# A change to a kernel

A Trainium2 kernel in raw Bass. Each change is traced through the code before it is run; then its result is given, and at the end why.

## The inputs

From the reference program:

~~~python
D_MODEL = 1024
BATCH = 1
SEQ = 1024
DEPTH = 1
DEC_BATCH = 8
DEC_SEQ = 4
PAST_LEN = 1024
PAGE_SIZE = 128
HEAD_DIM = 64
A_HEADS = 8
A_KV_HEADS = 2
A_GROUP = A_HEADS // A_KV_HEADS
IDX_HEADS = 8
IDX_DIM = 64
TOPK_MAX = 256
B_HEADS = 4
N_GROUPS = 3
DILATED_GROUPS = ((128, 1), (512, 4), (2048, 16))
MEM_TOKENS = 256
MEM_HEADS = 4
D_FF = ((8 * D_MODEL // 3 + 255) // 256) * 256
ROPE_THETA = 10000.0
RMS_EPS = 1e-6
BLOCK_Q = 128
A_Q = A_HEADS * HEAD_DIM
A_KV = A_KV_HEADS * HEAD_DIM
IDX_Q = IDX_HEADS * IDX_DIM
B_W = B_HEADS * HEAD_DIM
MEM_W = MEM_HEADS * HEAD_DIM
IN_SPLITS = (A_Q, A_KV, A_KV, IDX_Q, IDX_DIM, IDX_HEADS) + (B_W,) * (3 * N_GROUPS) + (D_MODEL, D_MODEL)
D_IN = sum(IN_SPLITS)
SPLIT_OFFSETS = tuple(int(c) for c in np.cumsum(IN_SPLITS)[:-1])
ATTN_SCALE = HEAD_DIM ** -0.5
IDX_SCALE = (IDX_HEADS * IDX_DIM) ** -0.5
kernel_name = "hybrid_dsa_dilated_gated_decoder_step"
~~~

The reference program's inputs, by name, type and shape:

~~~text
x_prompt: float32 [1, 1024, 1024]
x_sample: float32 [8, 4, 1024]
mem_prompt: float32 [1, 256, 1024]
cache_attn_kv: float32 [1, 80, 128, 2, 2, 64]
cache_idx_k: float32 [1, 80, 128, 64]
cache_win1_kv: float32 [1, 8, 128, 2, 4, 64]
cache_win2_kv: float32 [1, 8, 512, 2, 4, 64]
cache_win3_kv: float32 [1, 8, 1024, 2, 4, 64]
cache_mem_kv: float32 [1, 8, 256, 2, 4, 64]
page_table: int32 [8, 8]
g_mix: float32 [1, 1024]
w_in: float32 [1, 1024, 5704]
w_br_a: float32 [1, 512, 1024]
w_br_b: float32 [1, 256, 1024]
w_out: float32 [1, 1024, 1024]
g_mem: float32 [1, 1024]
w_mem_q: float32 [1, 1024, 256]
w_mem_kv: float32 [1, 1024, 512]
w_mem_o: float32 [1, 256, 1024]
g_ffn: float32 [1, 1024]
w_ffn_in: float32 [1, 1024, 5632]
w_ffn_out: float32 [1, 2816, 1024]
g_final: float32 [1024]
~~~

## The kernel

This version passes the check below. Parts that the changes do not touch are left out, as marked.

~~~python
import numpy as np
import concourse.bass as bass
from concourse import mybir
from contextlib import ExitStack
F32 = mybir.dt.float32
F32R = mybir.dt.float32r
I32 = mybir.dt.int32
ALU = mybir.AluOpType
ACT = mybir.ActivationFunctionType
AX = mybir.AxisListType.X
P = 128
D = 1024
KC = D // P
SEQ = 1024
NT = SEQ // P
DB, DS = 8, 4
# ... lines 17 to 23 left out
HD = 64
AH, AKV = 8, 2
IH = 8
BH = 4
# ... lines 28 to 34 left out
ATT_SCALE = HD ** -0.5
# ... lines 36 to 55 left out
FIRST_STEP = [min(s for s, st in enumerate(STEPS) if st[0] == n) for n in range(len(COLS))] + [len(STEPS)]
# ... lines 57 to 60 left out
PAGES_AT = {SAMPLE_FROM + 2 * b: b for b in range(DB + 1)}
SUM_AT = SAMPLE_FROM + 2 * DB + 2
EARLY = 8
GATE_FROM = FIRST_STEP[len(PROJ)]
WIN_UNITS = [(g, b) for g in range(3) for b in range(DB)]
# ... lines 66 to 83 left out
def constants():
# ... lines 85 to 88 left out
    pos = np.concatenate([np.arange(SEQ), PAST + np.tile(np.arange(DS), DB)]).astype(np.float32)
# ... lines 90 to 106 left out
    c["head_mask"] = np.concatenate([(row[:, None] % AH // 4 == np.arange(AKV)[None]), (row[:, None] % BH == np.arange(BH)[None])],
# ... lines 108 to 118 left out
    def sb(name, shape, dt=F32):
        return ctx.enter_context(nc.sbuf_tensor(name, shape, dt))
# ... lines 121 to 123 left out
    def sem(name):
        handles.append(nc.alloc_semaphore(name))
        return handles[-1]
    ctx.callback(lambda: (nc.clear_and_free_semaphores(handles), nc.all_engine_barrier()))
    return sb, ps, sem
def project_and_select(nc, d, sel, spare):
    ctx = ExitStack()
    with ctx:
        sb, ps, sem = alloc(nc, ctx)
        n_all = [sb(f"n_{x}", [P, KC * T + TP - T], F32R) for x in ("hi", "lo")]
# ... lines 134 to 151 left out
        pages = sb("pages", [1, DB * NPG], I32)
# ... lines 153 to 170 left out
        hmask = flat_rope[:, 1024:1024 + AKV + BH]
# ... lines 172 to 311 left out
        with nc.Block() as block:
            @block.sync
            def _(sp):
# ... lines 315 to 329 left out
                def load_near(u):
                    g, b = WIN_UNITS[u]
                    if u == 0:
                        sp.wait_ge(s_ssum, 3)
                        sp.wait_ge(s_sdot, DB)
# ... lines 335 to 345 left out
                def load_new():
                    sp.wait_ge(s_rot, FIRST_STEP[len(PROJ)])
                    sp.wait_ge(s_kpt, DB)
# ... lines 349 to 394 left out
                for s in range(FIRST_STEP[NIDX], len(STEPS)):
                    n, i, third = STEPS[s]
                    k = s - FIRST_STEP[n]
                    if s - 1 in PAGES_AT and 2 <= PAGES_AT[s - 1] + 2 < DB:
# ... lines 399 to 413 left out
            def _(act):
# ... lines 415 to 524 left out
                def exp_near():
                    act.wait_ge(s_soft, 1)
                    for g in range(3):
                        c, w = P * g, WIN_KEYS[g]
                        act.activation(probs[:, c:c + w], probs[:, c:c + w], ACT.Exp, scale=-1.0, bias=st[:, 2, g:g + 1], accum_out=st[:, 3, g:g + 1])
                        c = 384 + NS * g
                        e = act.activation(probs[:, c:c + NS], probs[:, c:c + NS], ACT.Exp, scale=-1.0, bias=st[:, 2, g:g + 1], accum_out=st[:, 4, g:g + 1])
                    e.then_inc(s_e, 1)
                    act.wait_ge(s_diff, 1)
                    act.activation(st[:, 6, :], st[:, 5, :], ACT.Exp).then_inc(s_w, 1)
# ... lines 535 to 543 left out
                for s in range(FIRST_STEP[NIDX], len(STEPS)):
# ... lines 545 to 562 left out
                    if s in PAGES_AT:
                        b = PAGES_AT[s]
                        if b < DB:
# ... lines 566 to 593 left out
            def _(pool):
                def split_lo(n, j):
# ... lines 596 to 598 left out
                    pool.tensor_tensor(w_lo[:, n % 2, 4 * j:4 * j + 4, 0:w], w_raw[:, f % RAW, :, 0:w],
                                       w_hi[:, n % 2, 4 * j:4 * j + 4, 0:w].bitcast(F32), ALU.subtract).then_inc(s_wlo, 1)
# ... lines 601 to 666 left out
            def _(dve):
# ... lines 668 to 682 left out
                def lo_norm(i):
                    r0, r = rows(i)
                    dve.wait_ge(s_nhi, i + 1)
                    for u in range(2):
                        a = dve.tensor_tensor(n_lo[:, 4 * u:4 * u + 4, r0:r0 + r],
                                              big[:, i % 2, 512 * u:512 * u + 512].rearrange("p (k c) -> p k c", c=P)[:, :, 0:r],
                                              n_hi[:, 4 * u:4 * u + 4, r0:r0 + r].bitcast(F32), ALU.subtract)
# ... lines 690 to 721 left out
                def best(group, rnd):
                    arrays = [(NS, SEL_OFF["s"], NKS) if key == "s" else (P, SEL_OFF[key], (key + 1) * P) for key in group]
                    for u, (r, o, n) in enumerate(arrays):
# ... lines 725 to 727 left out
                    for u, (r, o, n) in enumerate(arrays):
# ... lines 729 to 754 left out
                for u, (g, b) in enumerate(WIN_UNITS):
# ... lines 756 to 760 left out
                    if u == 6:
                        dve.wait_ge(s_new, 16 * 11)
                        for h in range(BH):
                            q = dve.tensor_scalar(q_exp[:, :, h, :], q_near_row[:, :, :], hmask[:, AKV + h:AKV + h + 1], None, ALU.mult)
                        q.then_inc(s_qexp, 1)
                dve.wait_ge(s_lt, 1)
                for g in range(3):
                    c, w = P * g, WIN_KEYS[g]
                    dve.tensor_tensor_reduce(out=probs[:, c:c + w], in0=pt[:, 0, c:c + w], in1=win[:, c:c + w], scale=-ATT_SCALE, scalar=3.0e38,
                                             op0=ALU.add, op1=ALU.min, accum_out=st[:, 0, g:g + 1])
                    c = 384 + NS * g
                    t = dve.tensor_tensor_reduce(out=probs[:, c:c + NS], in0=pt[:, 0, c:c + NS], in1=win[:, c:c + NS], scale=-ATT_SCALE,
# ... lines 773 to 777 left out
                dve.tensor_tensor(st[:, 5, :], st[:, 7, 0:1].broadcast_to([P, 3]), st[:, 2, :], ALU.subtract).then_inc(s_diff, 1)
# ... lines 779 to 792 left out
            def _(pe):
# ... lines 794 to 802 left out
                def project(s):
# ... lines 804 to 813 left out
                    if third is None:
                        out = pz[:, s % 2, 0:w]
                        for k in range(KC):
                            for p, (a, b) in enumerate(((0, w_hi), (1, w_hi), (0, w_lo))):
                                m = pe.matmul(out, tokens(a, k, i), b[:, n % 2, k, 0:w],
                                              start=(k == 0 and p == 0), stop=(k == KC - 1 and p == 2))
                    else:
                        out = pz[:, s % 2, 0:THIRD]
                        for k in range(KC):
                            for p, (a, b) in enumerate(((w_hi, n_hi), (w_hi, n_lo), (w_lo, n_hi))):
# ... lines 824 to 850 left out
                def dot_pair(p):
# ... lines 852 to 856 left out
                    for c in range(0, n, 512):
                        w = min(512, n - c)
                        for e in range(2):
                            lo = e * HD
                            m = pe.matmul(big[:, e, c:c + w], qi_t[lo:lo + HD, hp, (i - 2) * P:(i - 1) * P],
                                          ki_t[lo:lo + HD, c:c + w], start=True, stop=True)
# ... lines 863 to 886 left out
                def dot_new():
                    pe.wait_ge(s_kptev, DB)
# ... lines 889 to 943 left out
                for s in range(FIRST_STEP[NIDX], len(STEPS)):
# ... lines 945 to 951 left out
                    if s in PAGES_AT:
                        b = PAGES_AT[s]
                        if b < DB:
# ... lines 955 to 986 left out
def attend_window(nc, d, m_in, w_raw):
    ctx = ExitStack()
    with ctx:
        sb, ps, sem = alloc(nc, ctx)
# ... lines 991 to 997 left out
        p_s = ps("p_s", [P, 2, 1024])
        p_t = ps("p_t", [P, 2, 512])
        p_o = ps("p_o", [P, 512])
# ... lines 1001 to 1008 left out
        s_exp = sem("w_exp")
# ... lines 1010 to 1012 left out
        s_pv = sem("w_pv")
# ... lines 1014 to 1025 left out
        with nc.Block() as block:
            @block.sync
            def _(sp):
                sp.dma_start(ident[:, :], d["ident"]).then_inc(s_const, 16)
                sp.dma_start(masks[:, :], d["att_mask"]).then_inc(s_const, 16)
                for j in range(NB_J):
                    g, u = B_JOBS[j]
                    if j >= BR:
                        sp.wait_ge(s_pv, j - BR + 2)
# ... lines 1035 to 1042 left out
            def _(act):
# ... lines 1044 to 1048 left out
                def exp(j):
                    act.wait_ge(s_sm, j + 1)
                    u, w = j % 3, width(j) // BH
                    for h in range(BH):
                        e = act.activation(probs[:, u, h * w:(h + 1) * w], probs[:, u, h * w:(h + 1) * w], ACT.Exp, scale=-1.0,
                                           bias=ob_row[:, j % OR, 256 + h:257 + h], accum_out=ob_row[:, j % OR, 260 + h:261 + h])
                    e.then_inc(s_exp, 1)
                def take_probs(j):
                    act.wait_ge(s_pt, j + 1)
                    if j >= 2:
                        act.wait_ge(s_pv, j - 1)
                    act.activation(probs_t[:, j % 2, 0:512], p_t[:, 0, 0:512], ACT.Copy).then_inc(s_ptA, 1)
                def take_block(j):
                    g, u = B_JOBS[j]
                    act.wait_ge(s_pv, j + 1)
                    act.activation(ob_row[:, j % OR, 0:256], p_o[:, 0:256], ACT.Copy).then_inc(s_oev, 1)
                    act.wait_ge(s_oev, j + 1)
                    act.wait_ge(s_exp, j + 1)
# ... lines 1067 to 1078 left out
            def _(dve):
                def soft(j):
# ... lines 1081 to 1089 left out
                    for h in range(BH):
                        c = h % 2 * 512 + h // 2 * w
                        t = dve.tensor_tensor_reduce(out=probs[:, u, h * w:(h + 1) * w], in0=p_s[:, j % 2, c:c + w],
                                                     in1=masks[:, m0:m0 + w], scale=-ATT_SCALE, scalar=3.0e38,
                                                     op0=ALU.add, op1=ALU.min, accum_out=ob_row[:, j % OR, 256 + h:257 + h])
                    t.then_inc(s_sm, 1)
                def take_probs(j):
# ... lines 1097 to 1100 left out
                    if j >= 2:
                        dve.wait_ge(s_pv, j - 1)
# ... lines 1103 to 1110 left out
            def _(pe):
# ... lines 1112 to 1118 left out
                def logits(j):
# ... lines 1120 to 1124 left out
                    for h in range(BH):
                        lo = (h % 2) * HD
                        c = h % 2 * 512 + h // 2 * P * len(blocks)
                        for kb in blocks:
                            m = pe.matmul(p_s[:, j % 2, c:c + P], qk_t[lo:lo + HD, j % 3, h // 2, :], qk_t[lo:lo + HD, kb, 2 + h // 2, :],
# ... lines 1130 to 1132 left out
                def turn_probs(j):
                    pe.wait_ge(s_exp, j + 1)
# ... lines 1135 to 1141 left out
                def values(j):
# ... lines 1143 to 1150 left out
                    for h in range(BH):
                        for n, v in enumerate(slots):
                            m = pe.matmul(p_o[:, h * HD:(h + 1) * HD], probs_t[:, j % 2, c * P:(c + 1) * P],
                                          b_row[:, v, 512 + h * HD:512 + (h + 1) * HD], start=(n == 0), stop=(n == len(slots) - 1))
                            c += 1
                    m.then_inc(s_pv, 1)
# ... lines 1157 to 1166 left out
UNITS = [(i, g, c) for i in range(NT) for g in range(AKV) for c in range(i + 1)]
NU = len(UNITS)
UNITS_TO = [sum(1 for u in UNITS if u[0] < i) for i in range(NT + 1)]
MAXES = [(i, h, c) for i in range(NT) for h in range(AH) for c in range((i + 4) // 4)]
MAX_AT = {m: x for x, m in enumerate(MAXES)}
AUX = [[] for _ in range(NU + 6)]
def fill_aux():
# ... lines 1174 to 1177 left out
    for i in range(NT):
# ... lines 1179 to 1185 left out
        a, b = UNITS_TO[i], UNITS_TO[i + 1]
        span = max(1, b - a - 1)
        for x, job in enumerate(jobs):
            AUX[a + min(b - a - 1, x * span // len(jobs))].append(job)
    for n in range(2 * NT):
        done = UNITS_TO[n // 2] + (n % 2 + 1) * (n // 2 + 1) - 1
        AUX[done + 3].append(("t", n // 2, n % 2))
        AUX[done + 4].append(("o", n // 2, n % 2))
    return first
FIRST_AUX = fill_aux()
TURN_KINDS_A = ("tri", "q", "k", "b", "o")
TURN_KINDS_D = ("q", "k", "n", "t", "o")
TURN_ORDER = [t for jobs in [FIRST_AUX] + AUX for t in jobs if t[0] != "max"]
TURN_AT = {t: n for n, t in enumerate(TURN_ORDER)}
TAKEN_A = [sum(t[0] in TURN_KINDS_A for t in TURN_ORDER[:n + 1]) for n in range(len(TURN_ORDER))]
TAKEN_D = [sum(t[0] in TURN_KINDS_D for t in TURN_ORDER[:n + 1]) for n in range(len(TURN_ORDER))]
def attend_sparse(nc, d, sel, oa, kv_pages):
    ctx = ExitStack()
    with ctx:
        sb, ps, sem = alloc(nc, ctx)
        ident = sb("ident_a", [P, P])
        ident_r = sb("ident_ar", [P, P], F32R)
        cur = sb("cur_a", [P, P])
        first = sb("first_a", [P, 2 * P])
# ... lines 1210 to 1222 stand in the diff
        o_t = sb("o_t", [P, 2, 512])
        o_row = sb("o_row", [P, 2, 256])
        rden = sb("rden_a", [P, 2, 4])
        pages = sb("pages2", [1, DB * NPG], I32)
        p_s = ps("pa_s", [P, 2, 512])
        p_o = ps("pa_o", [P, 2, 512])
        p_m = ps("pa_m", [P, 2, 512])
# ... lines 1230 to 1238 left out
        s_v = [sem(f"a_v{u}") for u in range(2)]
        s_turn = sem("a_turn")
        s_tA = sem("a_tA")
        s_tD = sem("a_tD")
        s_qm = sem("a_qm")
        s_mx = sem("a_mx")
        s_mxD = sem("a_mxD")
# ... lines 1246 to 1251 stand in the diff
        def masked(i, c):
            return i in SEL_TILES or c == i
        def last_of(n):
            return UNITS_TO[n // 2] + (n % 2 + 1) * (n // 2 + 1) - 1
        def ready_A(i):
            return max(TAKEN_A[TURN_AT[t]] for t in TURN_ORDER if t[1] <= i and t[0] in ("tri", "q", "k", "b"))
        def ready_D(i):
            return max(TAKEN_D[TURN_AT[t]] for t in TURN_ORDER if t[1] <= i and t[0] in ("q", "k", "n"))
        with nc.Block() as block:
            @block.sync
            def _(sp):
                def load_tile(i):
                    if i >= 2:
                        sp.wait_ge(s_turn, TURN_AT[("k", i - 2, 0)] + 1)
                    rows = d["z_a"][i * P:(i + 1) * P, :]
                    queries = rows[:, 0:512].rearrange("p (h e) -> p h e", h=AH)
                    keys = rows[:, 512:640].rearrange("p (g e) -> p g e", g=AKV)
                    for c in range(2):
                        sp.dma_start(a_q[:, i % 2, :, c, :], queries).then_inc(s_row[i % 2], 16)
                        sp.dma_start(a_k[:, i % 2, :, c, :], keys).then_inc(s_row[i % 2], 16)
                    sp.dma_start(v_ext[:, i, :, 0:HD], rows[:, 640:768].rearrange("p (g e) -> p g e", g=AKV)).then_inc(s_v[i % 2], 16)
                def load_page(q):
                    pg = sp.value_load(pages[0:1, q:q + 1], min_val=0, max_val=d["n_phys"] - 1)
                    sp.dma_start(kv_pages[:, q // NPG, q % NPG, :], d["cache_attn_kv"][bass.ds(pg, 1), :, :].rearrange("a p c -> (a p) c")).then_inc(s_kv, 16)
# ... lines 1276 to 1287 left out
            def _(act):
                def take(t):
# ... lines 1290 to 1297 left out
                    elif kind == "q":
                        if i >= 3:
                            act.wait_ge(s_sc, UNITS_TO[i - 2])
# ... lines 1301 to 1304 left out
                    elif kind == "b":
                        if i >= 4:
                            act.wait_ge(s_sc, UNITS_TO[i - 1])
                        w = min(4, i + 1 - 4 * c)
                        out, src = bias_t[:, i % 2, 4 * c:4 * c + w, :], src[:, 0:w, :]
                    else:
                        out, src = oa[0][:, 2 * c:2 * c + 2, i * P:(i + 1) * P], src[:, 0:2, :]
# ... lines 1312 to 1320 stand in the diff
                        act.wait_ge(s_turn, TURN_AT[("t", n // 2 - 1, n % 2)] + 1)
                    act.activation(o_t[0:HD + 1, n % 2, :], p_o[0:HD + 1, n % 2, :], ACT.Copy).then_inc(s_oT, 1)
                act.wait_ge(s_const, 32)
                act.activation(ident_r[:, :], ident[:, :], ACT.Copy).then_inc(s_idr, 1)
                for t in FIRST_AUX:
                    take(t)
                for k in range(len(AUX)):
                    if k < NU:
                        exp(k)
                    for t in AUX[k]:
                        take(t)
                    if 0 <= k - 2 < NU:
                        i, g, c = UNITS[k - 2]
                        if c == i:
                            take_out(2 * i + g)
            @block.gpsimd
            def _(pool):
                def copy_hi(i, g):
                    pool.wait_ge(s_tA, TAKEN_A[TURN_AT[("q", i, g)]])
# ... lines 1340 to 1362 stand in the diff
                done = [0]
                def take(t):
                    kind, i, c = t
                    n = TURN_AT[t]
                    if kind not in TURN_KINDS_D:
                        return
                    dve.wait_ge(s_turn, n + 1)
# ... lines 1370 to 1385 left out
                    if kind == "q":
                        lo = q_st[HD:P, i % 3, 4 * c:4 * c + 4, :]
                        dve.tensor_tensor(lo, src[HD:P, :, :], lo.bitcast(F32), ALU.subtract).then_inc(s_tD, 1)
                    elif kind == "k":
                        x = slice(i * P, (i + 1) * P)
                        dve.tensor_tensor(k_lo[0:HD, :, x], src[0:HD, 0:2, :], k_hi[0:HD, :, x].bitcast(F32), ALU.subtract).then_inc(s_tD, 1)
                    else:
                        x = slice(i * P, (i + 1) * P)
                        dve.tensor_tensor(oa[1][:, 2 * c:2 * c + 2, x], src[:, 0:2, :], oa[0][:, 2 * c:2 * c + 2, x].bitcast(F32),
                                          ALU.subtract).then_inc(s_tD, 1)
                def row_max(i, h):
                    n = (i + 1) * P
                    for c in range((i + 4) // 4):
# ... lines 1399 to 1403 left out
                        dve.tensor_tensor_reduce(out=unused[:, x % 2, 0:w], in0=p_m[:, x % 2, 0:w], in1=bias, scale=-1.0, scalar=3.0e38,
# ... lines 1405 to 1414 left out
                for jobs in [FIRST_AUX] + AUX:
# ... lines 1416 to 1421 left out
            def _(pe):
                def turn(t):
# ... lines 1424 to 1436 left out
                    elif kind == "k":
                        for g in range(AKV):
# ... lines 1439 to 1468 left out
                def scores(k):
                    i, g, c = UNITS[k]
                    if k == UNITS_TO[i]:
# ... lines 1472 to 1474 left out
                    if k >= 2:
                        pe.wait_ge(s_exp, k - 1)
                    out = p_s[:, k % 2, :]
                    x = slice(c * P, (c + 1) * P)
                    m = pe.matmul(out, k_hi[:, g, x], q_st[:, i % 3, 4 * g:4 * g + 4, :], start=True, stop=False)
                    m = pe.matmul(out, k_lo[0:HD + AH, g, x], q_m[0:HD + AH, i % 3, 4 * g:4 * g + 4, :], start=False, stop=not masked(i, c))
                    if masked(i, c):
                        mask = bias_t[:, i % 2, c, :] if i in SEL_TILES else tri_t[:, :]
                        m = pe.matmul(out, ident_r[:, :], mask.unsqueeze(1).broadcast_to([P, 4, P]), start=False, stop=True)
                    m.then_inc(s_sc, 1)
# ... lines 1485 to 1498 stand in the diff
                pe.wait_ge(s_first, 1)
                for t in FIRST_AUX:
                    if t[0] == "max":
                        maxes(t[1], t[2])
                    else:
                        turn(t)
                for k in range(len(AUX)):
                    if k < NU:
                        scores(k)
                    for t in AUX[k]:
# ... lines 1509 to 1512 left out
                    if 0 <= k - 2 < NU:
                        values(k - 2)
def attend_sample_a(nc, d, sel, oa, ob, kv_pages, spare):
    ctx = ExitStack()
    with ctx:
        sb, ps, sem = alloc(nc, ctx)
        ident = sb("ident3", [P, P])
        hmask = sb("hmask3", [P, AKV + BH])
        row_exp = sb("row_exp3", [NS, 2, P])
        cb = sb("cb", [P, 3, NT, OBW])
        low = sb("low", [P, NT, 2, BH])
# ... lines 1524 to 1534 left out
        kv_late = sb("kv_late", [P, DB - PAGED, NPG, 2 * P])
        pages = sb("pages3", [1, DB * NPG], I32)
# ... lines 1537 to 1542 left out
        p_s = ps("p_s3", [P, 2, 512])
        p_n = ps("p_n3", [P, 512])
        p_o = ps("p_o3", [P, 512])
# ... lines 1546 to 1549 left out
        s_kv = [sem(f"b_kv{b}") for b in range(DB - PAGED)]
# ... lines 1551 to 1566 left out
        s_exp = sem("b_exp")
        s_pt = sem("b_pt")
        s_ptev = sem("b_ptev")
        s_pv = sem("b_pv")
# ... lines 1571 to 1577 left out
        with nc.Block() as block:
            @block.sync
            def _(sp):
# ... lines 1581 to 1592 left out
                for q in range(PAGED * NPG, DB * NPG):
# ... lines 1594 to 1603 left out
            def _(act):
                act.activation(ob[0][:, :, SEQ:T], spare[:, 0:2 * NS].rearrange("p (c r) -> p c r", c=2), ACT.Copy).then_inc(s_obs, 1)
                act.wait_ge(s_diff, 1)
                act.activation(ex[:, :, :, :], ex[:, :, :, :], ACT.Exp).then_inc(s_ex, 1)
# ... lines 1608 to 1610 left out
                for b in range(DB):
# ... lines 1612 to 1615 left out
                    if b % 4 == 3:
                        u = b // 4
                        act.wait_ge(s_sm, u + 1)
                        act.activation(probs[:, 0:NKS], probs[:, 0:NKS], ACT.Exp, scale=-1.0, bias=st[:, u, 0:1],
                                       accum_out=st[:, u, 1:2]).then_inc(s_exp, 1)
# ... lines 1621 to 1635 left out
            def _(dve):
# ... lines 1637 to 1643 left out
                for u in range(2):
                    for g in range(AKV):
# ... lines 1646 to 1649 left out
                chain(dve.tensor_tensor(low[:, :, 0, :], nm[0], nm[1], ALU.min))
                chain(dve.tensor_tensor(low[:, :, 1, :], low[:, :, 0, :], nm[2], ALU.min))
                for g in range(3):
                    t = dve.tensor_tensor(ex[:, g, :, :], low[:, :, 1, :], nm[g], ALU.subtract)
# ... lines 1654 to 1664 left out
                def soft(u):
# ... lines 1666 to 1668 left out
                    dve.tensor_scalar(probs[:, 0:PAST].rearrange("p (a c) -> p a c", a=2), p_s[:, :, :], -ATT_SCALE, None, ALU.mult)
                    chain(dve.tensor_scalar(probs[:, PAST:NKS], p_n[:, 0:NS], -ATT_SCALE, None, ALU.mult))
                    dve.tensor_reduce(st[:, u, 0:1], probs[:, 0:NKS], AX, ALU.min).then_inc(s_sm, 1)
                def out(u):
                    dve.wait_ge(s_exp, u + 1)
                    chain(dve.reciprocal(st[:, u, 2:3], st[:, u, 1:2]))
                    chain(dve.tensor_scalar(st[:, u, 3:5], hmask[:, 0:2], st[:, u, 2:3], None, ALU.mult))
                    dve.wait_ge(s_pv, 4 * u + 4)
                    chain(dve.tensor_scalar(o_half[:, u, 0, :], p_o[:, 0:HD], st[:, u, 3:4], None, ALU.mult))
                    dve.scalar_tensor_tensor(out=o_half[:, u, 1, :], in0=p_o[:, HD:P], scalar=st[:, u, 4:5], in1=o_half[:, u, 0, :],
# ... lines 1679 to 1692 left out
                for i in range(NT):
                    dve.wait_ge(s_chi, i + 1)
                    dve.tensor_tensor(ob[1][:, :, i * P:(i + 1) * P], p_t[:, i % 2, 0:256].rearrange("p (a c) -> p a c", a=2),
                                      ob[0][:, :, i * P:(i + 1) * P].bitcast(F32), ALU.subtract).then_inc(s_clo, 1)
                dve.wait_ge(s_obs, 1)
                dve.tensor_tensor(ob[1][:, :, SEQ:T], spare[:, 0:2 * NS].rearrange("p (c r) -> p c r", c=2), ob[0][:, :, SEQ:T].bitcast(F32), ALU.subtract)
                dve.wait_ge(s_ohi, 1)
                dve.tensor_tensor(oa[1][:, :, SEQ:T], p_n[:, 0:4 * NS].rearrange("p (a c) -> p a c", a=4),
                                  oa[0][:, :, SEQ:T].bitcast(F32), ALU.subtract)
            @block.tensor
            def _(pe):
# ... lines 1704 to 1722 left out
                def values(u):
                    for c in range(3):
                        pe.wait_ge(s_exp, u + 1)
# ... lines 1726 to 1735 left out
                    for b in range(4):
                        r = 32 * b
                        for k in range(9):
                            v = kv_of(4 * u + b)[:, k, P:2 * P] if k < NPG else v_new[:, :]
                            m = pe.matmul(p_o[r:r + 32, 0:P], probs_t[:, k, r:r + 32], v, start=(k == 0), stop=(k == 8))
                        m.then_inc(s_pv, 1)
                turn_keys(0)
                for b in range(DB):
                    u, r = b // 4, 32 * (b % 4)
                    if b % 4 == 0:
# ... lines 1746 to 1748 left out
                        for c in range(2):
                            pe.matmul(p_s[:, c, :], row_exp[:, u, :], bias[:, 512 * c:512 * c + 512], start=True, stop=False, skip_group_check=True)
# ... lines 1751 to 1754 left out
                    for c in range(2):
                        m = pe.matmul(p_s[r:r + 32, c, :], q_t[:, u, r:r + 32], k_t[:, b % 2, 512 * c:512 * c + 512], start=False, stop=True,
                                      skip_group_check=True)
                    m.then_inc(s_qk, 1)
                    if b + 1 < DB and b % 4 != 3:
                        turn_keys(b + 1)
                    if b % 4 == 3:
                        if b + 1 < DB:
# ... lines 1763 to 1778 left out
def mem_project(nc, d, km_t, vm, m_in, w_raw):
    ctx = ExitStack()
    with ctx:
        sb, ps, sem = alloc(nc, ctx)
# ... lines 1783 to 1802 left out
        with nc.Block() as block:
# ... lines 1804 to 1826 left out
            def _(dve):
                for u in range(2):
                    dve.wait_ge(s_whi, u + 1)
                    dve.tensor_tensor(w_lo[:, 4 * u:4 * u + 4, :], w_raw[:, 4 * u:4 * u + 4, :], w_hi[:, 4 * u:4 * u + 4, :].bitcast(F32), ALU.subtract).then_inc(s_wlo, 1)
                dve.wait_ge(s_hi, 1)
                for q in range(4):
                    a = dve.tensor_tensor(m_lo[:, 2 * q:2 * q + 2, :].rearrange("p k c -> p (k c)"), p_m[:, q, :],
                                          m_hi[:, 2 * q:2 * q + 2, :].rearrange("p k c -> p (k c)").bitcast(F32), ALU.subtract)
                a.then_inc(s_lo, 1)
            @block.tensor
            def _(pe):
# ... lines 1838 to 1844 left out
                for i in range(2):
                    for k in range(KC):
                        for p, (a, b) in enumerate(((m_hi, w_hi), (m_lo, w_hi), (m_hi, w_lo))):
# ... lines 1848 to 1889 left out
def merge(nc, d, oa, ob, h_t, n, inv, w_first, gains):
    ctx = ExitStack()
    with ctx:
        sb, ps, sem = alloc(nc, ctx)
# ... lines 1894 to 1926 left out
        with nc.Block() as block:
# ... lines 1928 to 1968 left out
            def _(act):
# ... lines 1970 to 1981 left out
                for s, (m, t) in enumerate(steps):
# ... lines 1983 to 2007 left out
            def _(dve):
                def split_lo(m):
                    dve.wait_ge(s_whi, m + 1)
                    k = 6 if m < KC else KC
                    dve.tensor_tensor(w_lo[:, m % 2, 0:k, :], w_raw[:, m % 2, 0:k, :], w_hi[:, m % 2, 0:k, :].bitcast(F32), ALU.subtract).then_inc(s_wlo, 1)
                def y_low(s):
                    m, t = steps[s]
                    dve.wait_ge(s_yhi, s + 1)
                    dve.tensor_tensor(n[1][:, m, t * THIRD:(t + 1) * THIRD], prod[:, s % 2, 0, :],
                                      n[0][:, m, t * THIRD:(t + 1) * THIRD].bitcast(F32), ALU.subtract).then_inc(s_ylo, 1)
# ... lines 2018 to 2023 left out
                for s, (m, t) in enumerate(steps):
# ... lines 2025 to 2044 left out
            def _(pe):
# ... lines 2046 to 2055 left out
                for s, (m, t) in enumerate(steps):
# ... lines 2057 to 2068 left out
                    for src, k0, k1, bank in parts:
                        for k in range(k0, k1):
                            for p, (w, x) in enumerate(((w_hi, src[0]), (w_hi, src[1]), (w_lo, src[0]))):
# ... lines 2072 to 2074 left out
def attend_mem(nc, d, km_t, vm, h_t, n, inv_in, inv_out, w_first, gains):
    ctx = ExitStack()
    with ctx:
        sb, ps, sem = alloc(nc, ctx)
# ... lines 2079 to 2084 left out
        om = [sb(f"om_{x}", [P, 2, T], F32R) for x in ("hi", "lo")]
# ... lines 2086 to 2092 left out
        v_s = sb("v_s7", [P, DB, 2, 256])
# ... lines 2094 to 2101 left out
        p_s = ps("p_s7", [P, 4, 512])
        p_t = ps("p_t7", [P, 2, 512])
        p_o = ps("p_o7", [P, 512])
# ... lines 2105 to 2114 left out
        s_v = sem("f_v")
# ... lines 2116 to 2133 left out
        s_exp = sem("f_exp")
# ... lines 2135 to 2137 left out
        s_pv = sem("f_pv")
# ... lines 2139 to 2156 left out
        with nc.Block() as block:
            @block.sync
            def _(sp):
                sp.dma_start(ident[:, :], d["ident"]).then_inc(s_const, 16)
                sp.dma_start(ones[:, :], d["ones"][:, 0:2]).then_inc(s_const, 16)
                for b in range(DB):
# ... lines 2163 to 2166 left out
                    sp.dma_start(v_s[:, b, :, :], src[:, :, 256:512]).then_inc(s_v, 16)
# ... lines 2168 to 2176 left out
            def _(act):
# ... lines 2178 to 2183 left out
                def high(t):
                    x = slice(t * THIRD, (t + 1) * THIRD)
                    for k in range(KC):
                        if t == 0 and k == 4:
                            split_hi(1)
                        act.activation(n[0][:, k, x], h_t[:, k, x], ACT.Copy, scale=gains[:, 0, k:k + 1]).then_inc(s_hi, 1)
# ... lines 2190 to 2195 left out
                for b in range(DB):
# ... lines 2197 to 2200 left out
                act.wait_ge(s_g, DB)
                act.activation(logit_t[:, :, :], p_x[:, 0:256].rearrange("p (a c) -> p a c", a=2), ACT.Copy).then_inc(s_gev, 1)
                act.wait_ge(s_snm, 1)
                act.activation(probs_s[:, :], p_x[:, 256:512], ACT.Exp, scale=ATT_SCALE, bias=st[:, 1:2], accum_out=st[:, 2:3]).then_inc(s_se, 1)
                for it in range(LAST):
                    i = it - 1
                    if 0 <= i < NT:
# ... lines 2208 to 2210 left out
                        for h in range(BH):
                            e = act.activation(probs[:, i % 2, h * 256:(h + 1) * 256], p_s[:, i % 2 * 2 + h % 2, h // 2 * 256:h // 2 * 256 + 256], ACT.Exp,
                                               scale=ATT_SCALE, bias=top[:, i % 2, h:h + 1], accum_out=den[:, i % 4, h:h + 1])
                        e.then_inc(s_exp, 1)
                    i = it - 2
                    if 0 <= i < NT:
                        act.wait_ge(s_pt, i + 1)
                        if i >= 2:
                            act.wait_ge(s_pv, i - 1)
# ... lines 2220 to 2229 left out
                for c in range(2):
                    for half in range(2):
                        r = HD * half
                        e = act.activation(om[0][r:r + HD, c, SEQ:T], p_o[r:r + HD, c * P + 2 * c + half:(c + 1) * P:BH], ACT.Copy)
                e.then_inc(s_shi, 1)
                for s, (m, t) in enumerate(outs):
# ... lines 2236 to 2238 left out
                    act.activation(n[0][:, m, x], h, ACT.Copy, scale=gains[:, 1, m:m + 1]).then_inc(s_nhi, 1)
# ... lines 2240 to 2247 left out
            def _(pool):
                pool.memset(q_bd[:, :, :], 0.0).then_inc(s_pad, 1)
                done = 0
                for s, (m, t) in enumerate(outs):
# ... lines 2252 to 2260 left out
            def _(dve):
                def split_lo(f):
                    u = f % 2
                    dve.wait_ge(s_whi, f + 1)
                    dve.tensor_tensor(w_lo[:, D * u:D * u + D], w_raw[:, D * u:D * u + D], w_hi[:, D * u:D * u + D].bitcast(F32), ALU.subtract).then_inc(s_wlo, 1)
                def low(t):
                    x = slice(t * THIRD, (t + 1) * THIRD)
                    for k in range(KC):
                        if t == 0 and k == 4:
                            split_lo(1)
                        dve.wait_ge(s_hi, t * KC + k + 1)
                        dve.scalar_tensor_tensor(out=n[1][:, k, x], in0=h_t[:, k, x], scalar=gains[:, 0, k:k + 1], in1=n[0][:, k, x].bitcast(F32),
                                                 op0=ALU.mult, op1=ALU.subtract).then_inc(s_lo, 1)
                def queries(s):
# ... lines 2275 to 2278 left out
                    dve.tensor_tensor(qm_t[:, c, x], p_s[:, s % 4, 0:THIRD], inv_in[:, x], ALU.mult).then_inc(s_qev, 1)
                split_lo(0)
                low(0)
                root.vector(dve)
                low(1)
                low(2)
# ... lines 2285 to 2296 left out
                dve.tensor_scalar(st[:, 1:2], st[:, 0:1], -ATT_SCALE, None, ALU.mult).then_inc(s_snm, 1)
# ... lines 2298 to 2301 left out
                for it in range(LAST):
                    i = it
                    if i < NT:
                        dve.wait_ge(s_qk, i + 1)
                        if i >= 2:
                            dve.wait_ge(s_exp, i - 1)
                        dve.tensor_reduce(rden[:, i % 2, :].rearrange("p (a c) -> p c a", a=2),
                                          p_s[:, i % 2 * 2:i % 2 * 2 + 2, :].rearrange("p a (c k) -> p a c k", c=2), AX, ALU.max).then_inc(s_max, 1)
                        dve.wait_ge(s_max, i + 1)
                        dve.tensor_scalar(top[:, i % 2, :], rden[:, i % 2, :], -ATT_SCALE, None, ALU.mult).then_inc(s_nm, 1)
                    i = it - 2
                    if 0 <= i < NT:
                        dve.wait_ge(s_pt, i + 1)
                        if i >= 2:
                            dve.wait_ge(s_pv, i - 1)
                        dve.tensor_copy(probs_t[:, i % 2, 512:1024], p_t[:, 1, :]).then_inc(s_ptD, 1)
                    i = it - 3
                    if 0 <= i < NT:
                        dve.wait_ge(s_pv, i + 1)
# ... lines 2321 to 2324 left out
                        dve.tensor_tensor(om_row[:, i % 2, :].rearrange("p (h e) -> p h e", h=BH), p_o[:, 0:256].rearrange("p (h e) -> p h e", h=BH),
                                          den[:, i % 4, :].unsqueeze(2).broadcast_to([P, BH, HD]), ALU.mult).then_inc(s_row, 1)
                        dve.wait_ge(s_ohi, i + 1)
                        dve.tensor_tensor(om[1][:, :, i * P:(i + 1) * P], p_x[:, 0:256].rearrange("p (a c) -> p a c", a=2),
                                          om[0][:, :, i * P:(i + 1) * P].bitcast(F32), ALU.subtract).then_inc(s_olo, 1)
                def next_low(s):
# ... lines 2331 to 2333 left out
                    dve.scalar_tensor_tensor(out=n[1][:, m, x], in0=h_t[:, m, x], scalar=gains[:, 1, m:m + 1], in1=n[0][:, m, x].bitcast(F32),
                                             op0=ALU.mult, op1=ALU.subtract).then_inc(s_nlo, 1)
# ... lines 2336 to 2338 left out
                for c in range(2):
                    for half in range(2):
                        r = HD * half
                        e = dve.tensor_tensor(om[1][r:r + HD, c, SEQ:T], p_o[r:r + HD, c * P + 2 * c + half:(c + 1) * P:BH],
                                              om[0][r:r + HD, c, SEQ:T].bitcast(F32), ALU.subtract)
                e.then_inc(s_slo, 1)
                for s, (m, t) in enumerate(outs):
                    h = h_t[:, m, t * THIRD:(t + 1) * THIRD]
                    dve.wait_ge(s_y, s + 1)
                    dve.tensor_tensor(h, h, p_s[:, s % 4, 0:THIRD], ALU.add).then_inc(s_h, 1)
# ... lines 2349 to 2352 left out
            def _(pe):
                for s in range(NQ):
# ... lines 2355 to 2357 left out
                    for k in range(KC):
# ... lines 2359 to 2364 left out
                        for p, (a, b) in enumerate(((w_hi, n[0]), (w_hi, n[1]), (w_lo, n[0]))):
                            m = pe.matmul(p_s[:, s % 4, 0:THIRD], a[:, w], b[:, k, x], start=(k == 0 and p == 0), stop=(k == KC - 1 and p == 2))
# ... lines 2367 to 2373 left out
                for b in range(DB + 1):
                    if b < DB:
# ... lines 2376 to 2397 left out
                for it in range(LAST):
                    i = it
                    if i < NT:
                        if i >= 2:
                            pe.wait_ge(s_exp, i - 1)
                        for h in range(BH):
                            lo = h % 2 * HD
                            m = pe.matmul(p_s[:, i % 2 * 2 + h % 2, h // 2 * 256:h // 2 * 256 + 256], qm_t[lo:lo + HD, h // 2, i * P:(i + 1) * P],
                                          km_t[lo:lo + HD, h // 2, :], start=True, stop=True)
# ... lines 2407 to 2418 left out
                    if 0 <= i < NT:
                        pe.wait_ge(s_exp, i + 1)
# ... lines 2421 to 2427 left out
                    if 0 <= i < NT:
# ... lines 2429 to 2432 left out
                        for h in range(BH):
                            for a in range(2):
                                m = pe.matmul(p_o[:, h * HD:(h + 1) * HD], probs_t[:, i % 2, h * 256 + a * P:h * 256 + (a + 1) * P],
                                              vm[:, a, h * HD:(h + 1) * HD], start=(a == 0), stop=(a == 1))
                        m.then_inc(s_pv, 1)
# ... lines 2438 to 2443 left out
                pe.wait_ge(s_v, 16 * DB)
                pe.wait_ge(s_row, NT)
                for b in range(DB):
                    for c in range(2):
                        for a in range(2):
                            x = pe.matmul(p_o[:, c * P + 16 * b:c * P + 16 * b + 16], v_s[:, b, a, c * P:(c + 1) * P],
# ... lines 2450 to 2454 left out
                for s, (m, t) in enumerate(outs):
# ... lines 2456 to 2458 left out
                    for k in range(2):
                        w = slice(k * D + m * P, k * D + (m + 1) * P)
                        for p, (a, b) in enumerate(((w_hi, om[0]), (w_hi, om[1]), (w_lo, om[0]))):
                            y = pe.matmul(p_s[:, s % 4, 0:THIRD], a[:, w], b[:, k, x], start=(k == 0 and p == 0), stop=(k == 1 and p == 2))
                    y.then_inc(s_y, 1)
def feed_forward(nc, d, h_t, n, inv, w_first):
    ctx = ExitStack()
    with ctx:
        sb, ps, sem = alloc(nc, ctx)
# ... lines 2468 to 2523 left out
        with nc.Block() as block:
# ... lines 2525 to 2590 left out
            def _(dve):
                def split_gate(f, u):
                    dve.wait_ge(s_ghi, f + 1)
                    dve.tensor_tensor(g_lo[:, u, :, :], g_raw[u][:, :, :], g_hi[:, u, :, :].bitcast(F32), ALU.subtract).then_inc(s_glo, 1)
                def split_out(j):
                    for u in range(2):
                        dve.wait_ge(s_ohi, 2 * j + u + 1)
                        dve.tensor_tensor(o_lo[:, u, :], o_raw[:, u, :], o_hi[:, u, :].bitcast(F32), ALU.subtract).then_inc(s_olo, 1)
# ... lines 2599 to 2605 left out
                def step(j, u, slot):
# ... lines 2607 to 2611 left out
                    for t in range(3):
# ... lines 2613 to 2622 left out
                        dve.tensor_tensor(a_lo[:, slot, t, :], prod[:, (u + t) % 2, :], a_hi[:, slot, t, :].bitcast(F32), ALU.subtract).then_inc(s_alo, 1)
# ... lines 2624 to 2644 left out
                for q, (m, t) in enumerate(last):
# ... lines 2646 to 2652 left out
            def _(pe):
                def gate_up(j, u):
# ... lines 2655 to 2657 left out
                    for t in range(3):
                        if not first(j, u):
                            pe.wait_ge(s_up, 3 * f + t - 2)
                        for e in range(2):
                            for k in range(KC):
                                w = slice(k * P, (k + 1) * P)
                                for p, (a, b) in enumerate(((g_hi, n[0]), (g_hi, n[1]), (g_lo, n[0]))):
# ... lines 2665 to 2704 left out
        def on(stack, name, shape, dt=F32, side="left"):
# ... lines 2706 to 2791 left out
~~~

## The check

Each version is built for the chip and then run in the instruction-level simulator with its race detector on. The run must end, and the outputs must be finite and agree with the reference within bounds. A version can fail by a data race, a semaphore race, a deadlock, NaN or inf, wrong values, a read of memory that it has not written, or a refusal by the build. The simulator fills memory that was never written with NaN and refuses most reads of bytes that still belong to an earlier tile.

## Change 1, to the kernel above

~~~diff
--- before.py
+++ after.py
@@ -1210,13 +1210,15 @@
         tri_t = sb("tri_t", [P, P], F32R)
         a_q = sb("a_q", [P, 2, AH, 2, HD])
         a_k = sb("a_k", [P, 2, AKV, 2, HD])
-        v_ext = sb("v_ext", [P, NT, AKV, HD + 1])
+        v_ext = sb("v_ext", [P, NT, AKV, HD + 2])
         q_st = sb("q_st", [P, 3, AH, P], F32R)
         q_m = sb("q_m", [P, 3, AH, P], F32R)
         k_hi = sb("k_hi", [P, AKV, SEQ], F32R)
         k_lo = sb("k_lo", [P, AKV, SEQ], F32R)
         bias_t = sb("bias_t", [P, 2, NT, P], F32R)
-        e_t = sb("e_t", [P, 4, 512])
+        v_st = [sb(f"v_st_{x}", [P, NT, AKV, HD + 2], F32R) for x in ("hi", "lo")]
+        e_t = sb("e_t", [P, 2, 512])
+        e_st = [sb(f"e_st_{x}", [P, 3, 512], F32R) for x in ("hi", "lo")]
         unused = sb("unused_a", [P, 2, 512])
         nm_row = sb("nm_row", [P, 2, HD + AH])
         nm_two = sb("nm_two", [P, 2, AH])
@@ -1246,6 +1248,9 @@
         s_nm = sem("a_nm")
         s_sc = sem("a_sc")
         s_exp = sem("a_exp")
+        s_elo = sem("a_elo")
+        s_vhi = sem("a_vhi")
+        s_vlo = sem("a_vlo")
         s_pv = sem("a_pv")
         s_oT = sem("a_oT")
         s_rd = sem("a_rd")
@@ -1312,9 +1317,12 @@
                     act.activation(out, src, ACT.Copy).then_inc(s_tA, 1)
                 def exp(k):
                     act.wait_ge(s_sc, k + 1)
-                    if k >= 4:
-                        act.wait_ge(s_pv, k - 3)
-                    act.activation(e_t[:, k % 4, :], p_s[:, k % 2, :], ACT.Exp, scale=ATT_SCALE).then_inc(s_exp, 1)
+                    if k >= 3:
+                        act.wait_ge(s_pv, k - 2)
+                    if k >= 2:
+                        act.wait_ge(s_elo, k - 1)
+                    act.activation(e_st[0][:, k % 3, :], p_s[:, k % 2, :], ACT.Exp, scale=ATT_SCALE)
+                    act.activation(e_t[:, k % 2, :], p_s[:, k % 2, :], ACT.Exp, scale=ATT_SCALE).then_inc(s_exp, 1)
                 def take_out(n):
                     act.wait_ge(s_pv, last_of(n) + 1)
                     if n >= 2:
@@ -1340,23 +1348,43 @@
                     if i >= 3:
                         pool.wait_ge(s_sc, UNITS_TO[i - 2])
                     pool.tensor_copy(q_m[0:HD, i % 3, 4 * g:4 * g + 4, :], q_st[0:HD, i % 3, 4 * g:4 * g + 4, :]).then_inc(s_qm, 1)
+                def split_v(i):
+                    pool.wait_ge(s_v[i % 2], 16 * (i // 2 + 1))
+                    pool.tensor_copy(v_st[0][:, i, :, :], v_ext[:, i, :, :]).then_inc(s_vhi, 1)
+                    pool.wait_ge(s_vhi, i + 1)
+                    pool.tensor_tensor(v_st[1][:, i, :, :], v_ext[:, i, :, :], v_st[0][:, i, :, :].bitcast(F32), ALU.subtract).then_inc(s_vlo, 1)
+                def low(k):
+                    pool.wait_ge(s_exp, k + 1)
+                    pool.tensor_tensor(e_st[1][:, k % 3, :], e_t[:, k % 2, :], e_st[0][:, k % 3, :].bitcast(F32), ALU.subtract).then_inc(s_elo, 1)
                 def keep_window(g, b):
                     dst = d["new_win_sample"][g]
                     keep = dst.shape[1] - DS
                     have = d["cache_win"][g].shape[1]
                     pool.dma_start(dst[b, 0:keep, :], d["cache_win"][g][b, have - keep:have, :]).then_inc(s_win, 16)
-                pool.memset(v_ext[:, :, :, HD:HD + 1], 1.0)
+                pool.memset(v_ext[:, :, :, HD:HD + 2], 1.0)
                 pool.memset(nm_row[:, :, 0:HD], 0.0).then_inc(s_set, 1)
                 pool.wait_ge(s_set, 1)
                 for g in range(3):
                     keep = d["new_win_sample"][g].shape[1] - DS
                     new = d["z_b"][g][SEQ:T, :].rearrange("(b t) c -> b t c", t=DS)
                     pool.dma_start(d["new_win_sample"][g][:, keep:keep + DS, :], new[:, :, 256:768]).then_inc(s_win, 16)
-                for i in range(NT):
-                    copy_hi(i, 0)
-                    copy_hi(i, 1)
-                    for x in range(3 * i, 3 * i + 3):
-                        keep_window(x // DB, x % DB)
+                for t in FIRST_AUX:
+                    if t[0] == "q":
+                        copy_hi(t[1], t[2])
+                split_v(0)
+                split_v(1)
+                kept = 0
+                for k in range(len(AUX)):
+                    if k < NU:
+                        low(k)
+                        if k == UNITS_TO[UNITS[k][0]] and 2 <= UNITS[k][0] + 1 < NT:
+                            split_v(UNITS[k][0] + 1)
+                        if k % 3 == 2:
+                            keep_window(kept // DB, kept % DB)
+                            kept += 1
+                    for t in AUX[k]:
+                        if t[0] == "q":
+                            copy_hi(t[1], t[2])
                 pool.wait_ge(s_win, 16 * 3 * (DB + 1))
             @block.vector
             def _(dve):
@@ -1485,14 +1513,14 @@
                 def values(k):
                     i, g, c = UNITS[k]
                     n = 2 * i + g
-                    pe.wait_ge(s_exp, k + 1)
+                    pe.wait_ge(s_elo, k + 1)
                     if c == 0:
-                        pe.wait_ge(s_v[i % 2], 16 * (i // 2 + 1))
-                        if i >= 1:
-                            pe.wait_ge(s_v[(i - 1) % 2], 16 * ((i - 1) // 2 + 1))
+                        pe.wait_ge(s_vlo, i + 1)
                         if n >= 2:
                             pe.wait_ge(s_oT, n - 1)
-                    pe.matmul(p_o[0:HD + 1, n % 2, :], v_ext[:, c, g, :], e_t[:, k % 4, :], start=(c == 0), stop=(c == i)).then_inc(s_pv, 1)
+                    for p, (a, b) in enumerate(((0, 0), (0, 1), (1, 0))):
+                        m = pe.matmul(p_o[0:HD + 2, n % 2, :], v_st[a][:, c, g, :], e_st[b][:, k % 3, :], start=(c == 0 and p == 0), stop=(c == i and p == 2))
+                    m.then_inc(s_pv, 1)
                 pe.wait_ge(s_const, 32)
                 pe.wait_ge(s_set, 1)
                 pe.wait_ge(s_idr, 1)
~~~

### Trace

1. The diff, in order.
   - Buffers: `v_ext` has 66 columns. New are `v_st` hi/lo [P,8,2,66] F32R and `e_st` hi/lo [P,3,512] F32R. `e_t` shrinks from 4 slots to 2.
   - Semaphores: `s_elo`, `s_vhi` and `s_vlo` are added.
   - `exp(k)`: the waits are `s_pv` >= k-2 and `s_elo` >= k-1. Two activations read bank k%2 of `p_s`.
   - GpSimd: `split_v` and `low` are added, the memset covers columns 64:66, and `copy_hi` and `keep_window` are rescheduled.
   - PE `values(k)`: the waits become `s_elo` and `s_vlo`. Three matmuls go into `p_o[0:66, n%2, :]`, with one increment.

2. Space. `v_ext` grows 4160 to 4224 bytes (+64). `v_st` adds 2*4224 = 8448, `e_st` adds 2*6144 = 12288, and `e_t` drops 8192 to 4096. The net is +16704 bytes per partition. Many allocations and the sizes of `kv_pages` and `sel` are left out, so the total cannot be formed. This stays a residual risk. PSUM allocation does not change.

3. Counts. Tile i has 2(i+1) units, so `UNITS_TO` = 0, 2, 6, 12, 20, 30, 42, 56, 72 and NU = 72. `k % 3 == 2` holds at k = 2, 5, ..., 71, which is 24 trips, and `kept` runs 0..23 for 3 groups of 8. With the 3 earlier DMAs that makes 27*16 = 432, which equals `16 * 3 * (DB + 1)`. The final wait is met exactly.

4. Does `split_v` cover each tile? Tiles 0 and 1 come before the loop. Inside it, k = 2, 6, 12, 20, 30, 42 gives tiles 2..7. At k = 0 the index is 1 and fails `2 <=`; at k = 56 it is 8 and fails `< NT`. Eight calls in order make `s_vlo` reach i+1 when tile i is split. `values` at c == 0 waits for `s_vlo` >= i+1 and reads slots 0..i, all of them complete.

5. Are all bytes of `v_st` defined? `split_v` copies all 66 columns. Columns 0:64 come from the load, awaited with `s_v[i % 2]` >= 16*(i//2+1). Columns 64:66 come from `pool.memset(v_ext[:, :, :, HD:HD + 2], 1.0)`, followed by the `nm_row` memset and `pool.wait_ge(s_set, 1)`. The copy works on the same partitions, so each Q7 core reads what it wrote itself. The stale-read hazard the Trainium skill gives for GpSimd concerns another core's partitions and does not arise. The subtract reads `v_st[0]` after `pool.wait_ge(s_vhi, i + 1)`.

6. Can tile i+2's value load feed the wait for tile i? Both use `s_v[i % 2]`, and the later load is gated only by the turn of k(i), which does not prove v(i) landed. By the Trainium skill's page on DMA, two transfers in flight on one semaphore can mix partial increments. The removed PE wait stood at the first `values` of tile i, after the scores needing k(i), so the second load could be in flight there too. The new wait for tile i stands at unit `UNITS_TO[i-1]`, which is earlier. The exposure exists in principle but the diff does not widen it: it has the same semaphore, thresholds and gate, with an earlier observation. It remains a small risk.

7. `exp`, by hand.
   - k = 0: only `s_sc` >= 1 is needed. It writes `e_st[0]` slot 0 and `e_t` slot 0.
   - k = 2: `s_elo` >= 1, so low(0) has finished with `e_t` slot 0.
   - k = 3: `s_pv` >= 1 means values(0) released `e_st` slot 0, and `s_elo` >= 2 means low(1) released `e_t` slot 1; low(0), the other reader of `e_st[0]` slot 0, is earlier still.
   - k = 30: values(27) and low(28) are done; slots 0 and 0 are free.
   - k = 71: `s_pv` >= 69 and `s_elo` >= 70 release slots 2 and 1.

8. The first activation carries no increment. Is its write complete when `s_exp` rises? ScalarE's queue is strict FIFO, and the passing `exp(j)` of `attend_window` likewise publishes four activations through the last one's increment, with PE then reading all four. `scores(k+2)` waits for `s_exp` >= k+1, so both reads of bank k%2 precede the overwrite by the same argument.

9. `low(k)` overwrites `e_st[1][:, k % 3]`, read by values(k-3), and GpSimd has no `s_pv` wait. It waits for `s_exp` >= k+1, whose activation waited for `s_pv` >= k-2, meaning values(k-3) completed. The chain orders it. PE waits for `s_elo` >= k+1; `low(k)` itself followed `s_exp`, so `e_st[0]` is visible too.

10. Deadlock among PE, ACT and GpSimd. In iteration k, PE runs scores(k), AUX[k], then values(k-2), which needs low(k-2). That needs exp(k-2), which needs values(k-5) and low(k-4), all earlier. Ahead of low(k-2), GpSimd has the `copy_hi` of AUX up to k-3, and PE and ACT have passed those turns. exp(k) needs values(k-3), from PE iteration k-1, after that iteration's turns; ACT's takes for AUX[k-1] precede exp(k), so the turns can drain. At k = 72, values(70) needs low(70); at k = 73, values(71) needs `s_elo` >= 72. Both come.

11. Moving `copy_hi` behind `low(k)`: can scores of a new tile starve? Its q jobs sit in an earlier AUX index j. GpSimd reaches them after low(j), which needs only scores(j) and older values. `fill_aux` uses `x * span // len(jobs)`, which stays inside its tile. Each q is copied once, in turn order. Which tile each job list serves is left out. The `s_sc` >= `UNITS_TO[i-2]` wait is shared with ACT's take of q, which GpSimd already waits for through `s_tA`, so it adds no new cycle.

12. `split_v(i+1)` at `UNITS_TO[i]` needs load i+1, gated by the turn of k(i-1), which PE had passed before scoring tile i-1. Any further wait on the sync queue is in lines left out.

13. Operand rules. `low` and `split_v` touch SBUF only, as GpSimd must. Its F32R output from a subtract with `.bitcast(F32)` matches the form of `split_lo`. The copy from F32 to F32R is new on GpSimd; if it rounds, hi+lo restores the value. The matmuls pair F32R with F32R, K = 128, M = 66, N = 512, which is one 2 KiB bank.

14. Accumulation. `start` is set only at c == 0, p == 0, and `stop` at c == i, p == 2. Pairs (hi,hi), (hi,lo), (lo,hi) omit only lo*lo. The ones columns have hi = 1, lo = 0, so row 64 sums the exponentials. `take_out` copies rows 0:65; row 65 goes unused. Bank n%2 is reused after `s_oT` >= n-1. `s_pv` still gains one per unit, keeping `last_of(n) + 1` valid.

15. Weighing. No printed line gives a fault. The riskiest new access is GpSimd's overwrite of `e_st[1][:, k % 3]`, closed by `act.wait_ge(s_pv, k - 2)` through `s_exp`. What remains is the unsummed SBUF growth and the shared `s_v` semaphore. The forecast is a pass.

Verdict before the run: it passes the check (chance of passing: 82 in 100).

### Result

The version failed with a semaphore race.

~~~text
SemaphoreRace: SP (I-10347) increments semaphore 110:a_v1 from 16 to 32 and is not ordered after Pool (I-11489)'s wait for it >= 16, which can be met by SP (I-10221) (incremented it to 16) and also by this update: on hardware the wait may pass after either.
~~~

## Trying a fix

Step 6 already names this hazard. `a_v1` is `s_v[1]`: Pool's `>= 16` is the wait of `split_v(1)`, and SP's increment from 16 to 32 is tile 3's value load. A repair can order that load after Pool's wait, for both parities.

~~~diff
--- before.py
+++ after.py
@@ -1269,4 +1269,5 @@
                     if i >= 2:
                         sp.wait_ge(s_turn, TURN_AT[("k", i - 2, 0)] + 1)
+                        sp.wait_ge(s_vhi, i - 1)
                     rows = d["z_a"][i * P:(i + 1) * P, :]
                     queries = rows[:, 0:512].rearrange("p (h e) -> p h e", h=AH)
@@ -1369,9 +1370,9 @@
                     new = d["z_b"][g][SEQ:T, :].rearrange("(b t) c -> b t c", t=DS)
                     pool.dma_start(d["new_win_sample"][g][:, keep:keep + DS, :], new[:, :, 256:768]).then_inc(s_win, 16)
+                split_v(0)
+                split_v(1)
                 for t in FIRST_AUX:
                     if t[0] == "q":
                         copy_hi(t[1], t[2])
-                split_v(0)
-                split_v(1)
                 kept = 0
                 for k in range(len(AUX)):
~~~

`s_vhi` reaches i-1 only after `split_v(i - 2)` passed its `s_v` wait, so every load of tile i follows it. Later `s_vhi` increments follow the counted ones on Pool. The new risk is deadlock: tiles 2 and 3 need only the first two splits, now ahead of any `copy_hi`; later loads need a split at `UNITS_TO[i - 3]`, likely well before their turns. The left-out job lists and SP lines keep some doubt. Space is unchanged. Chance of passing: 85 in 100.

The patched version passed the check.

The run confirms that `sp.wait_ge(s_vhi, i - 1)` closes the race; the patched version was not run on a chip. It cures the fault: tile i's load follows the awaited value load of tile i-2. It also puts tile i's query and key loads behind the wait, which the fault does not require; a wait just before the `v_ext` load would leave those out, though that placement was not run. Moving both splits ahead of `copy_hi` was not tested alone and hedges against the left-out contents of `FIRST_AUX`.

## Why change 1 failed

The rule that decides is the one whose breach the message reports: an update that can also meet a wait is safe when it is ordered after that wait, or after the increments that the wait counted. The printed `s_turn` gate supplies neither: it counts PE's turn of tile i-2's keys, and no printed line puts that turn after Pool's wait or after the landing of tile i-2's values.

Before the change PE observed `s_v` itself, the engine whose turns feed `s_turn`. The printed gate still precedes PE's wait, so the print does not establish what fully protected it.

The trace in hindsight. Step 6 reached the exact place and dismissed it: "The exposure exists in principle but the diff does not widen it: it has the same semaphore, thresholds and gate, with an earlier observation." The observer had moved from PE to GpSimd, so the ordering had to be proved afresh for that engine. Listing every increment of `s_v[1]` (to 16, 32, 48 and 64, for tiles 1, 3, 5 and 7) and asking what orders the second after Pool's wait, or after the increment to 16, finds nothing in the printed lines of the failing version: no wait on Pool's work or on `s_v` stands in `load_tile`. Step 5 rests on the same wait when it calls the load of columns 0:64 "awaited": increments of tile i+2's load can help to meet it, so it does not prove that tile i's values have landed. Calling this "a small risk" and forecasting a pass leaned on the old code having passed.

Step 15 then says that no printed line gives a fault, which sits badly with step 6.

To carry over. When a change moves the wait on an alternating DMA semaphore to another engine, check that the next load which increments that semaphore is ordered after the new engine's wait, or after the increments which that wait counts. A gate counting a different engine's work does not by itself show this.
